# A change to a kernel

A Trainium2 kernel in Tile. Each change is traced through the code before it is run; then its result is given, and at the end why.

## The inputs

From the reference program:

~~~python
D_MODEL = 1024
BATCH = 1
SEQ = 512
DEPTH = 1
GRID_W = 64
CTX_LEN = 256
N_ADA = 6
DIFF_HEADS = 8
DIFF_DH = 64
Q_W = 2 * DIFF_HEADS * DIFF_DH
K_W = 2 * DIFF_HEADS * DIFF_DH
V_W = DIFF_HEADS * 2 * DIFF_DH
ATTN_OUT = V_W
Q_BLK = 128
ROPE_BASE = 10000.0
SGU_CHUNK = 128
SGU_GROUPS = 8
SGU_W = 1024
SGU_GROUP_W = SGU_W // SGU_GROUPS
Z_W = 2 * SGU_W
GATE_W = 2 * D_MODEL
IN_W = Q_W + K_W + V_W + Z_W + GATE_W
PEER_HEADS = 8
PEER_N_KEYS = 128
PEER_N_EXPERTS = PEER_N_KEYS * PEER_N_KEYS
PEER_TOPK = 16
PEER_PK_DIM = 128
PEER_Q_DIM = 2 * PEER_PK_DIM
PEER_BLK = 128
RMS_EPS = 1e-6
kernel_name = 'hybrid_diffattn_sgu_peer_dit_layer'
_drawn_inputs = setup_inputs
def setup_inputs(seed: int = 0) -> dict:
    key = jax.random.key(seed)
    ks = jax.random.split(key, 28)
    D = D_MODEL
    def nrm(k, shape, scale):
        return jax.random.normal(k, shape, jnp.float32) * scale
    return {
        'x': nrm(ks[0], (BATCH, SEQ, D), 1.0),
        'c': nrm(ks[1], (BATCH, D), 1.0),
        'ctx': nrm(ks[2], (BATCH, CTX_LEN, D), 1.0),
        'c_ctx': nrm(ks[3], (D,), 1.0),
        'w_ada': nrm(ks[4], (DEPTH, D, N_ADA * D), 0.2 * D ** -0.5),
        'b_ada': nrm(ks[5], (DEPTH, N_ADA * D), 0.02),
        'g_pre_mix': 1.0 + nrm(ks[6], (DEPTH, D), 0.02),
        'g_post_mix': 1.0 + nrm(ks[7], (DEPTH, D), 0.02),
        'g_pre_ffn': 1.0 + nrm(ks[8], (DEPTH, D), 0.02),
        'g_post_ffn': 1.0 + nrm(ks[9], (DEPTH, D), 0.02),
        'w_in': nrm(ks[10], (DEPTH, D, IN_W), D ** -0.5),
        'b_gate': nrm(ks[11], (DEPTH, GATE_W), 0.02),
        'lambda_q1': nrm(ks[12], (DEPTH, DIFF_DH), 0.1),
        'lambda_k1': nrm(ks[13], (DEPTH, DIFF_DH), 0.1),
        'lambda_q2': nrm(ks[14], (DEPTH, DIFF_DH), 0.1),
        'lambda_k2': nrm(ks[15], (DEPTH, DIFF_DH), 0.1),
        'subln_g': 1.0 + nrm(ks[16], (DEPTH, 2 * DIFF_DH), 0.02),
        'sgu_ln_g': 1.0 + nrm(ks[17], (DEPTH, SGU_W), 0.02),
        'sgu_ln_b': nrm(ks[18], (DEPTH, SGU_W), 0.02),
        'sgu_w': nrm(ks[19], (DEPTH, SGU_GROUPS, SGU_CHUNK, SGU_CHUNK), SGU_CHUNK ** -0.5),
        'sgu_b': 1.0 + nrm(ks[20], (DEPTH, SGU_GROUPS, SGU_CHUNK), 0.02),
        'w_branch_attn': nrm(ks[21], (DEPTH, ATTN_OUT, D), ATTN_OUT ** -0.5),
        'w_branch_sgu': nrm(ks[22], (DEPTH, SGU_W, D), SGU_W ** -0.5),
        'w_out': nrm(ks[23], (DEPTH, D, D), D ** -0.5),
        'peer_w_query': nrm(ks[24], (DEPTH, D, PEER_HEADS * PEER_Q_DIM), D ** -0.5),
        'peer_sub_keys': nrm(ks[25], (DEPTH, 2, PEER_N_KEYS, PEER_PK_DIM), PEER_PK_DIM ** -0.5),
        'peer_u': nrm(ks[26], (DEPTH, PEER_N_EXPERTS, D), D ** -0.5),
        'peer_v': nrm(ks[27], (DEPTH, PEER_N_EXPERTS, D), D ** -0.5),
    }
def setup_inputs(seed=0):
    import zlib
    import numpy as np
    out = dict(_drawn_inputs(seed))
    spreads = {}
    factors = {'g_pre_mix': 6.108,
     'g_post_mix': 7.556,
     'g_pre_ffn': 2.878,
     'g_post_ffn': 8.0,
     'b_gate': 8.0,
     'lambda_q1': 4.827,
     'lambda_k1': 2.951,
     'lambda_q2': 8.0,
     'lambda_k2': 4.675,
     'subln_g': 8.0,
     'sgu_ln_g': 8.0,
     'sgu_ln_b': 8.0,
     'sgu_b': 8.0}
    for name, (base, spread) in spreads.items():
        noise = np.random.default_rng([zlib.crc32(name.encode()), seed]).standard_normal(out[name].shape)
        drawn = base * np.exp(spread * noise) if base else spread * noise
        out[name] = __import__('jax').numpy.asarray(drawn.astype(out[name].dtype))
    for name, factor in factors.items():
        out[name] = (out[name] * factor).astype(out[name].dtype)
    return out
~~~

## The kernel

This version passes the check below. Parts that the changes do not touch are left out, as marked.

~~~python
import math
from collections import deque
from contextlib import ExitStack
import numpy as np
import concourse.bacc as bacc
import concourse.bass as bass
import concourse.tile as tile
from concourse import mybir
from concourse.bass_utils import run_bass_kernel_spmd
from concourse.masks import make_identity
F32 = mybir.dt.float32
F32R = mybir.dt.float32r
BF16 = mybir.dt.bfloat16
I32 = mybir.dt.int32
U32 = mybir.dt.uint32
AF = mybir.ActivationFunctionType
ALU = mybir.AluOpType
AX = mybir.AxisListType
PSUM = bass.MemoryType.PSUM
DRAM = bass.MemoryType.DRAM
P = 128
D = 1024
T = 512
NX = 256
NC_ = 8
NT = 4
GRID_W = 64
TOPK = 16
NH = 8
EPS = 1e-6
LAM_INIT = 0.8 - 0.6 * math.exp(0.0)
NEG = -3.0e38
C_GPM, C_GPOM, C_GPF, C_GPOF, C_ADA, C_GATE, C_SUB = 0, 8, 16, 24, 32, 80, 96
N_COLS = 97
R_C, R_CC, R_LNG, R_LNB, R_SB, R_LAM = 0, 1024, 2048, 3072, 4096, 5120
N_ROWS = 5376
IDX_V, IDX_K, IDX_Q, IDX_ZU, IDX_ZV = 0, 8, 16, 24, 32
IDX_GS, IDX_BS, IDX_GA, IDX_BA, IDX_OUT, IDX_QRY = 40, 48, 56, 64, 72, 80
N_W = 96
NA = 1
NB = NT - NA
TB = NB * P
AHEAD = 3
GCH = 8
NBLK = 128
SPILL = 74
def body(ctx, nc, tc, a, out):
    cp = ctx.enter_context(tc.tile_pool(name="cp", bufs=1))
    sm = ctx.enter_context(tc.tile_pool(name="sm", bufs=4))
    dp = ctx.enter_context(tc.tile_pool(name="dp", bufs=1, space=DRAM))
    wp = ctx.enter_context(tc.tile_pool(name="wp", bufs=3))
    fs = ctx.enter_context(ExitStack())
    fp = fs.enter_context(tc.tile_pool(name="fp", bufs=1))
    hs = ExitStack()
    hp_ = hs.enter_context(tc.tile_pool(name="hp", bufs=1))
    ident = cp.tile([P, P], F32, name="ident")
    make_identity(nc, ident)
    ones = cp.tile([P, P], F32, name="ones")
    nc.vector.memset(ones, 1.0)
    mhalf = cp.tile([P, 1], F32, name="mhalf")
    nc.vector.memset(mhalf, -0.5)
    cols = cp.tile([P, N_COLS], F32, name="cols")
    nc.sync.dma_start(cols, a["cols"])
    xnew_d = dp.tile([NT, P, D], F32, name="xnew_d")
    gS_d = dp.tile([SPILL, P, TB], F32, name="gS_d")
    G_d = dp.tile([NBLK // GCH, P, TB, GCH], F32, name="G_d")
    def rsqrt(o, x, scale, eps):
        n = o.shape[-1]
        nc.vector.tensor_scalar(o, x, scale, eps, op0=ALU.mult, op1=ALU.add)
        nc.gpsimd.tensor_tensor(o, o, mhalf.to_broadcast([P, n]), op=ALU.pow)
    def bcast_row(dst, off, n):
        nc.sync.dma_start(dst, a["rows"][:, off:off + n].to_broadcast([P, n]))
    U_START, U_QRY = (2, 0), ((1, 3), (1, 3))
    n_ahead = SPILL + AHEAD
    EARLY = 4
    plains = [IDX_ZU + g for g in range(EARLY, 8)] + [IDX_GS + n for n in range(5)] + [IDX_GA + n for n in range(4, 8)]
    def plan():
# ... lines 78 to 117 left out
        for b in range(NBLK):
            if b >= SPILL and b + AHEAD < NBLK:
                yield "u", b + AHEAD
            yield "v", b
    order = list(plan())
# ... lines 123 to 128 left out
    RAWS, SPLITS = 4, 3
    state = {"load": 0, "split": 0}
    def w_load(i):
        kind, n = order[i]
        src = {"w": lambda: a["w"][n], "w2": lambda: a["w"][n], "q": lambda: a["w"][n], "a": lambda: a["wada"][n], "u": lambda: a["uT"][n],
               "v": lambda: a["uv"][n * P:(n + 1) * P, D:]}[kind]()
        r = wp.tile([P, D], F32, name="w_raw", tag="w_raw", bufs=RAWS)
        nc.sync.dma_start(r, src)
        raws[i] = r
    def w_split(i):
# ... lines 139 to 144 left out
        else:
            hi = wp.tile([P, D], F32R, name="w_hi", tag="w_hi", bufs=3)
            lo = wp.tile([P, D], F32R, name="w_lo", tag="w_lo", bufs=3)
# ... lines 148 to 152 left out
    def w_low(upto=None):
        while lows and (upto is None or lows[0][0] <= upto):
            i, lo, r, hi = lows.popleft()
            eng = nc.gpsimd if order[i] in on_pool else nc.vector
            eng.tensor_tensor(lo, r, hi.bitcast(F32), op=ALU.subtract)
    def w_ahead(loads, splits):
        while state["load"] < min(loads, len(order)):
            w_load(state["load"])
            state["load"] += 1
        while state["split"] < min(splits, len(order)):
            w_split(state["split"])
            state["split"] += 1
    def w_get(kind, n, splits=SPLITS):
        i = place[kind, n]
        w_ahead(i + RAWS, i + splits)
        w_low(i)
        return ready.pop(i)
    def mm3(ps, lh, ll, rh, rl, first, last):
        nc.tensor.matmul(ps, lh, rh, start=first, stop=False)
        nc.tensor.matmul(ps, lh, rl, start=False, stop=False)
        nc.tensor.matmul(ps, ll, rh, start=False, stop=last)
    hT = [hp_.tile([P, NC_, T], F32R, name=f"hT{k}") for k in range(2)]
    vnat = fp.tile([P, 6, D], F32, name="vnat", tag="big_a")
    zu_d = dp.tile([8, P, T], F32, name="zu_d")
    gs_d = dp.tile([5, P, T], F32, name="gs_d")
    ga_d = dp.tile([8, P, T], F32, name="ga_d")
    rc_d = dp.tile([1, NX], F32, name="rc_d")
    rows_d = dp.tile([4, D], F32, name="rows_d")
    mod = cp.tile([P, 2, 48], F32, name="mod")
    sil = [fp.tile([P, D], F32, name="sil0")]
    att = ExitStack()
    ap_ = att.enter_context(tc.tile_pool(name="attn1", bufs=1))
    hcT = [ap_.tile([P, NC_, NX], F32R, name=f"hcT{k}") for k in range(2)]
    ET = mybir.EngineType
    by_hand = {ET.Pool, ET.DVE, ET.Activation, ET.PE}
    with tc.manual_schedule(engines=by_hand), tc.tile_pool(name="st0", bufs=1) as s0, tc.tile_pool(name="st0w", bufs=4) as s0w:
        xT = s0.tile([P, NC_, T], F32, name="xT")
        cT = s0.tile([P, NC_, NX], F32, name="cT")
        for c in range(0, NC_, 2):
            nc.sync.dma_start(xT[:, c:c + 2], a["xT"][:, c:c + 2])
        sil.append(s0.tile([P, D], F32, name="sil1"))
        bcast_row(sil[0], R_C, D)
        sca = s0.tile([P, 2, 8], F32, name="sca")
        rb = [s0.tile([P, n], F32, name=f"rb{n}") for n in (T, NX)]
        ws, cn = {}, []
        def ada_load(c, k):
            for i in (8 + c, c):
                ws[k, i] = s0w.tile([P, D], F32, name="ada_w", bufs=8)
                nc.sync.dma_start(ws[k, i], a["wada"][i])
# ... lines 202 to 207 left out
        def dots(c, k, parts=(0, 1)):
            for i in [(8 + c, c)[p] for p in parts]:
                junk = s0w.tile([P, D], BF16, name="ada_j", bufs=1)
                nc.vector.scalar_tensor_tensor(junk, ws.pop((k, i)), 1.0, sil[k], op0=ALU.mult, op1=ALU.mult,
                                               accum_out=mod[:, k, i:i + 1])
            if parts == (0,):
                return
            both = mod[:, k, c:16:8]
            nc.vector.tensor_tensor(both, both, cols[:, C_ADA + c:C_ADA + 16:8], op=ALU.add)
            nc.vector.scalar_tensor_tensor(sca[:, k, c:c + 1], mod[:, k, 8 + c:9 + c], 1.0, cols[:, C_GPM + c:C_GPM + c + 1],
                                           op0=ALU.add, op1=ALU.mult)
        def modulate(c, k):
            src, dst = ((xT, hT), (cT, hcT))[k]
            nc.vector.scalar_tensor_tensor(src[:, c], src[:, c], sca[:, k, c:c + 1], rb[k], op0=ALU.mult, op1=ALU.mult)
            nc.scalar.activation(dst[0][:, c], src[:, c], AF.Identity, bias=mod[:, k, c:c + 1])
        def modulate_low(c, k):
            src, dst = ((xT, hT), (cT, hcT))[k]
            nc.vector.scalar_tensor_tensor(dst[1][:, c], src[:, c], mod[:, k, c:c + 1], dst[0][:, c].bitcast(F32),
                                           op0=ALU.add, op1=ALU.subtract)
        with tc.tile_pool(name="ps0", bufs=1, space=PSUM) as ps0:
            ssq = rb[0]
            for c in range(NC_):
# ... lines 230 to 232 left out
                sq = s0w.tile([P, T], F32, name="sq", bufs=3)
                nc.scalar.activation(sq, xT[:, c], AF.Square)
                nc.vector.tensor_tensor(ssq, ssq, sq, op=ALU.add)
            pss = ps0.tile([P, NT], F32, name="pss")
# ... lines 237 to 239 left out
            rx = s0.tile([P, NT], F32, name="rx")
# ... lines 241 to 244 left out
            pr = ps0.tile([P, T], F32, name="prb")
# ... lines 246 to 255 left out
        for i in range(2):
            cn.append(vnat[:, NT + i])
            nc.sync.dma_start(cn[i], a["ctx"][i])
        def ctx_norm():
            rc = s0.tile([P, 2], F32, name="rc")
            for i in range(2):
                nc.scalar.activation(cn[i], cn[i], AF.Square, accum_out=rc[:, i:i + 1])
            rsqrt(rc, rc, 1.0 / D, EPS)
            nc.sync.dma_start(rc_d.rearrange("o (i p) -> p (o i)", p=P), rc)
        with tc.tile_pool(name="psv", bufs=1, space=PSUM) as psv:
            def v_part(kind, src, tiles, row0, ahead):
                pv = [psv.tile([P, 512], F32, name=f"pv{i}") for i in range(2 * tiles)]
# ... lines 268 to 304 left out
            def chain_ctx(c):
                if c + 2 < NC_:
                    ada_load(c + 2, 1)
                if c + 1 < NC_:
                    dots(c + 1, 1)
                modulate(c, 1)
                modulate_low(c, 1)
            def early(g):
                wh, wl = w_get("w", IDX_ZU + g)
                w_low()
                ps = psv.tile([P, 512], F32, name=f"pv{4 + g % 4}")
                for c in range(NC_):
                    w = slice(c * P, c * P + P)
                    mm3(ps, wh[:, w], wl[:, w], hT[0][:, c], hT[1][:, c], c == 0, c == NC_ - 1)
                chain_ctx(g)
                o = s0w.tile([P, T], F32, name="sq", bufs=3)
                nc.scalar.activation(o, ps, AF.Copy)
                nc.sync.dma_start(zu_d[g], o)
            def ahead_ctx(c):
                w_low()
                if c + EARLY < NC_:
                    chain_ctx(c + EARLY)
# ... lines 327 to 332 left out
    onat = fp.tile([P, NT, D], F32, name="onat", tag="big_b")
    with att, tc.tile_pool(name="at1", bufs=1) as a1, tc.tile_pool(name="at2", bufs=2) as a2, \
            tc.tile_pool(name="pss", bufs=1, space=PSUM) as pss, \
            tc.tile_pool(name="psp", bufs=2, space=PSUM) as psp, tc.tile_pool(name="psb", bufs=1, space=PSUM) as psb:
        lamr = a1.tile([P, 256], F32, name="lamr")
        bcast_row(lamr, R_LAM, 256)
        ld = a1.tile([P, 64], F32, name="ld")
        le = a1.tile([P, 2], F32, name="le")
# ... lines 341 to 344 left out
        nlam = a1.tile([P, 1], F32, name="nlam")
        nc.vector.tensor_tensor(nlam, le[:, 1:2], le[:, 0:1], op=ALU.subtract)
        nc.vector.tensor_scalar_add(nlam, nlam, -LAM_INIT)
        ropeC = a1.tile([P, T], F32, name="ropeC")
        nc.sync.dma_start(ropeC, a["rope"][0])
        ropeS = a1.tile([P, T], F32, name="ropeS")
        nc.sync.dma_start(ropeS, a["rope"][1])
        ENG_QR = nc.gpsimd
        ENG_KR = nc.vector
        ENG_QL = nc.gpsimd
        ENG_KL = nc.vector
# ... lines 356 to 358 left out
        def hi_lo(hi, lo, src, eng=nc.vector):
            nc.scalar.activation(hi, src, AF.Copy)
            eng.tensor_tensor(lo, src, hi.bitcast(F32), op=ALU.subtract)
        def proj(j):
            ks[j] = a2.tile([P, 2, 2, T + NX], F32R, name="ks")
            for part in (2, 0, 1):
# ... lines 365 to 367 left out
                ps = psp.tile([P, 512], F32, name="ps_proj")
# ... lines 369 to 377 left out
                raw = a2.tile([P, T], F32, name="rp_raw")
                nc.scalar.activation(raw, ps, AF.Copy)
                sw = a2.tile([P, T], F32, name="rp_sw", bufs=1)
# ... lines 381 to 386 left out
        def parts(j, part, ps):
# ... lines 388 to 398 left out
            qs[j] = a2.tile([P, 2, T], F32R, name="qs")
            ql = a2.tile([P, T], F32R, name="ql", bufs=1)
# ... lines 401 to 404 left out
        def plain(w, dst):
            wh, wl = w_get("w", w)
            ps = psp.tile([P, 512], F32, name="ps_proj")
            for c in range(NC_):
                w = slice(c * P, c * P + P)
                mm3(ps, wh[:, w], wl[:, w], hT[0][:, c], hT[1][:, c], c == 0, c == NC_ - 1)
            o = a2.tile([P, T], F32, name="plain")
            nc.scalar.activation(o, ps, AF.Copy)
            nc.sync.dma_start(dst, o)
        places = [zu_d[g] for g in range(EARLY, 8)] + [gs_d[n] for n in range(5)] + [ga_d[n] for n in range(4, 8)]
        more = iter(zip(plains, places))
        def scores(j, t):
            ps = pss.tile([P, 2, T + NX], F32, name="ps_s")
# ... lines 418 to 423 left out
            mx = sm.tile([P, 2], F32, name="mx")
            nc.vector.reduce_max(mx, ps, axis=AX.X)
            nc.vector.tensor_scalar_mul(mx, mx, -0.125)
            E = a2.tile([P, 2, T + NX], F32, name="E")
            z = sm.tile([P, 2], F32, name="z", bufs=10)
# ... lines 429 to 431 left out
            rz = sm.tile([P, 2], F32, name="rz", bufs=10)
            nc.vector.reciprocal(rz, z)
            w = sm.tile([P, 1], F32, name="wz")
# ... lines 435 to 438 left out
        def av_t(j, t, E, rz):
            pt = psb.tile([P, 6, P], F32, name="ps_t", bufs=1)
            for k in range(6):
                nc.tensor.transpose(pt[:, k], E[:, 0, k * P:k * P + P], ident)
            aT = a2.tile([P, 6, P], F32, name="aT")
            nc.scalar.activation(aT[:, 0:3], pt[:, 0:3], AF.Copy)
            nc.vector.tensor_copy(aT[:, 3:6], pt[:, 3:6])
            return j, t, aT, rz
        def av(j, t, aT, rz):
            if t == 0:
                st["o"] = psb.tile([P, NT, P], F32, name="ps_o", bufs=1)
                st["ss"] = sm.tile([P, NT], F32, name="o_ss", bufs=2)
                st["rz"] = sm.tile([P, NT], F32, name="o_rz", bufs=2)
# ... lines 452 to 455 left out
            junk = a2.tile([P, P], F32, name="o_j")
            nc.scalar.activation(junk, po[:, t], AF.Square, scale=rz[:, 0:1], accum_out=st["ss"][:, t:t + 1])
            if t == NT - 1:
                r = sm.tile([P, NT], F32, name="o_r", bufs=2)
# ... lines 460 to 468 left out
        AV_AT = 1.4
        PER = 6.6
# ... lines 471 to 497 left out
    mg = [fp.tile([P, NC_, T], F32R, name="mg0", tag="big_a"), None]
    with tc.tile_pool(name="sg1", bufs=1) as s1, tc.tile_pool(name="sg2", bufs=2) as s2:
        vln = s1.tile([P, NT, D], F32, name="vln", tag="x16")
        lng = s1.tile([P, D], F32, name="lng")
        lnb = s1.tile([P, D], F32, name="lnb")
        sgb = s1.tile([P, 8, P], F32, name="sgb")
        wsT = s1.tile([P, 8, P], F32, name="wsT")
        big = [s1.tile([P, NC_, T], F32R, name=f"sT{k}", tag=f"big{k}") for k in range(2)]
        with tc.tile_pool(name="pz", bufs=1, space=PSUM) as pzp, tc.tile_pool(name="pu", bufs=2, space=PSUM) as pu:
            us = {}
            def z_u(g):
                us[g] = s2.tile([P, T], F32, name="u_g", bufs=3)
                nc.sync.dma_start(us[g], zu_d[g])
                nc.scalar.activation(us[g], us[g], AF.Gelu)
            LN_POOL = 0
            ZU = 2
            zs = s1.tile([P, NT, 2], F32, name="zs")
            def ada_late(i):
                w = w_get("a", i)
                junk = s2.tile([P, D], BF16, name="ad_j", bufs=1)
                nc.vector.scalar_tensor_tensor(junk, w, 1.0, sil[0], op0=ALU.mult, op1=ALU.mult,
                                               accum_out=mod[:, 0, i:i + 1])
            for half in range(2):
                pz = [pzp.tile([P, 512], F32, name=f"pz{t}") for t in range(NT)]
# ... lines 522 to 542 left out
            for t in range(NT):
                v = vln[:, t]
                s = sm.tile([P, 1], F32, name="ln_s")
                nc.vector.tensor_tensor(s, zs[:, t, 0:1], zs[:, t, 1:2], op=ALU.add)
                nc.vector.tensor_scalar_mul(s, s, -1.0 / D)
                junk = s2.tile([P, D], BF16, name="ln_j", bufs=1)
                ss = sm.tile([P, 1], F32, name="ln_ss")
# ... lines 550 to 555 left out
            def product(w, src, name):
                wh, wl = w_get("w", w)
                pg = pu.tile([P, T], F32, name=name)
                for c in range(NC_):
                    w = slice(c * P, c * P + P)
                    mm3(pg, wh[:, w], wl[:, w], src[0][:, c], src[1][:, c], c == 0, c == NC_ - 1)
                return pg
            def gate_logits(k, n, away=None):
                pg = product((IDX_GS, IDX_GA)[k] + n, hT, "ps_g")
                g = gates[k, n] = s2.tile([P, T], F32, name="gate", bufs=5)
                nc.scalar.activation(g, pg, AF.Copy)
                if away is not None:
                    nc.sync.dma_start(away, gates.pop((k, n)))
            def gate(k, n, away):
                if (k, n) not in gates:
                    gates[k, n] = s2.tile([P, T], F32, name="gate", bufs=5)
                    nc.sync.dma_start(gates[k, n], away[n])
                b = C_GATE + 8 * (1 - k) + n
                nc.scalar.activation(gates[k, n], gates[k, n], AF.Sigmoid, bias=cols[:, b:b + 1])
                return gates.pop((k, n))
            def mix(g):
                u = us.pop(g)
                pm = pu.tile([P, NT, P], F32, name="ps_m")
                for t in range(NT):
                    nc.tensor.matmul(pm[:, t], vln[:, t, g * P:g * P + P], wsT[:, g], start=True, stop=True)
                m = s2.tile([P, NT, P], F32, name="m_g", bufs=1)
                nc.vector.tensor_tensor(m, pm, sgb[:, g:g + 1].to_broadcast([P, NT, P]), op=ALU.add)
                mf = m.rearrange("p a b -> p (a b)")
                nc.vector.tensor_tensor(mf, mf, u, op=ALU.mult)
                nc.scalar.activation(big[0][:, g], mf, AF.Copy)
                nc.vector.tensor_tensor(big[1][:, g], mf, big[0][:, g].bitcast(F32), op=ALU.subtract)
# ... lines 587 to 594 left out
            msgu = s1.tile([P, NC_, T], F32, name="msgu", tag="x16")
# ... lines 596 to 600 left out
            oT = [s1.tile([P, NC_, T], F32R, name=f"oT{k}", tag=f"big{k}") for k in range(2)]
            subg = s1.tile([P, 1], F32, name="subg")
            nc.vector.tensor_scalar_mul(subg, cols[:, C_SUB:C_SUB + 1], 1.0 - LAM_INIT)
            for j in range(NH):
                po = pu.tile([P, T], F32, name="ps_ot", tag="ps_m")
# ... lines 606 to 610 left out
            mg[1] = fp.tile([P, NC_, T], F32R, name="mg1", tag="big_b")
# ... lines 612 to 625 left out
            pm = pu.tile([32, P], F32, name="pm_rows", tag="ps_m")
            nc.tensor.transpose(pm, m[:, 16:48], ident)
            mrow = s2.tile([32, P], F32, name="mrow", bufs=1)
# ... lines 629 to 631 left out
    late = ctx.enter_context(tc.tile_pool(name="late", bufs=1, side="right"))
    h2B = [late.tile([P, NC_, TB], F32R, name=f"h2B{k}") for k in range(2)]
    h2A = [late.tile([P, D], F32, name=f"h2A{t}") for t in range(NA)]
    eidx = late.tile([P, NA, P], I32, name="eidx")
    gate = late.tile([P, NT, P], F32, name="gate")
    psu = ctx.enter_context(tc.tile_pool(name="psu", bufs=2, space=PSUM))
    ctx.enter_context(tc.manual_schedule(engines=by_hand))
    with tc.tile_pool(name="o1", bufs=1) as o1, tc.tile_pool(name="o2", bufs=2) as o2:
        rowt = {}
        for i, k in enumerate(("gg1", "sh2", "gsc2")):
            t = o1.tile([P, D], F32, name=f"row_{k}")
            nc.sync.dma_start(t, rows_d[i:i + 1].to_broadcast([P, D]))
            rowt[k] = t
        RING = 2
        for c in range(RING, NC_):
            dest["w", IDX_OUT + c] = [o1.tile([P, D], F32R, name=f"wo{c}{k}") for k in range(2)]
        with tc.tile_pool(name="py", bufs=1, space=PSUM) as pyp:
            y, xt, yn, ss = {}, {}, {}, {}
            wo = []
            def product_y(c, tiles):
                wh, wl = wo[c]
                for t in tiles:
                    q = slice(t * P, t * P + P)
                    for half in range(2):
                        r = slice(half * 512, half * 512 + 512)
                        mm3(y[t][:, r], mg[0][:, c, q], mg[1][:, c, q], wh[:, r], wl[:, r], c == 0, c == NC_ - 1)
            def norm_y(t):
                xt[t] = o2.tile([P, D], F32, name="x_nat")
                nc.sync.dma_start(xt[t], a["x"][t])
                yn[t] = o2.tile([P, D], F32, name="yn", bufs=NB) if t < NB else h2A[t - NB]
                r1 = sm.tile([P, 1], F32, name="r1")
                nc.scalar.activation(yn[t], y[t], AF.Square, accum_out=r1)
                rsqrt(r1, r1, 1.0 / D, EPS)
                nc.vector.scalar_tensor_tensor(yn[t], y.pop(t), r1, rowt["gg1"], op0=ALU.mult, op1=ALU.mult)
            def x_new(t):
                nc.vector.tensor_tensor(xt[t], xt[t], yn[t], op=ALU.add)
                nc.sync.dma_start(xnew_d[t], xt[t])
                ss[t] = sm.tile([P, 1], F32, name="ss2")
                nc.scalar.activation(yn[t], xt[t], AF.Square, accum_out=ss[t])
                rsqrt(ss[t], ss[t], 1.0 / D, EPS)
            def norm_h2(t):
                nc.vector.scalar_tensor_tensor(yn[t], xt[t], ss[t], rowt["gsc2"], op0=ALU.mult, op1=ALU.mult)
                nc.vector.tensor_tensor(yn[t], yn[t], rowt["sh2"], op=ALU.add)
            def turn_h2(t):
                pt = pyp.tile([P, NC_, P], F32, name="ps_h2t", tag=f"py{1 + t % 2}")
                for c in range(NC_):
                    nc.tensor.transpose(pt[:, c], yn[t][:, c * P:c * P + P], ident)
                q = slice(t * P, t * P + P)
                nc.scalar.activation(h2B[0][:, :, q], pt, AF.Copy)
                nc.vector.tensor_tensor(h2B[1][:, :, q], pt, h2B[0][:, :, q].bitcast(F32), op=ALU.subtract)
            for t in range(2):
                y[t] = pyp.tile([P, D], F32, name=f"py{t}")
            for c in range(NC_):
                wo.append(w_get("w", IDX_OUT + c, 2 if c == NC_ - 1 else SPLITS))
                product_y(c, range(2))
            for t in range(2):
                norm_y(t)
                x_new(t)
            for t in range(2, NT):
                y[t] = pyp.tile([P, D], F32, name="py2" if t == 2 else "py3", tag=f"py{2 if t == 2 else 0}")
                for c in range(NC_):
                    product_y(c, [t])
                if t == 2:
                    norm_h2(0)
                    norm_h2(1)
                    norm_y(2)
                    x_new(2)
                    norm_h2(2)
            w_ahead(place["u", 1] + RAWS, place["u", 1] + 2)
            for t in range(NB):
                turn_h2(t)
            norm_y(NT - 1)
            x_new(NT - 1)
            norm_h2(NT - 1)
    fs.close()
    ring = ctx.enter_context(tc.tile_pool(name="ring", bufs=AHEAD + 2))
    ge = ctx.enter_context(tc.tile_pool(name="ge", bufs=1))
    acc = [ge.tile([P, D], F32, name=f"acc{t}") for t in range(NA)]
    def u_pass(b, w=None):
        wh, wl = w or w_get("u", b)
        ps = psu.tile([P, TB], F32, name="ps_u")
        for c in range(NC_):
            w = slice(c * P, c * P + P)
            mm3(ps, wh[:, w], wl[:, w], h2B[0][:, c], h2B[1][:, c], c == 0, c == NC_ - 1)
        g = ring.tile([P, TB], F32, name="gS")
        nc.scalar.activation(g, ps, AF.Gelu)
        if b < SPILL:
            nc.sync.dma_start(gS_d[b], g)
            return None
        return g
    def gelu_back(b):
        if gS[b] is None:
            gS[b] = ring.tile([P, TB], F32, name="gS")
            nc.sync.dma_start(gS[b], gS_d[b])
    LEAD = 3
    ADV_Q = (2.2, 4.4)
    PICKS_G, PICKS_V = 0.16, 0.26
    RESERVE = 2
    UA = 1
    UB = 1
    G_TO = 42
    G_FROM = 10
    steps = [(t, k) for t in range(NB, NT) for k in range(P)]
    n_steps = len(steps)
    coming, dots_, pend = [], [], []
    def fetch(t, k):
        g = ge.tile([P, 2 * D], F32, name="uv", bufs=LEAD + 2)
        nc.gpsimd.indirect_dma_start(out=g, out_offset=None, in_=a["uv"],
                                     in_offset=bass.IndirectOffsetOnAxis(ap=eidx[:, t - NB, k:k + 1], axis=0))
        return t, k, g
    def dot(t, k, g):
        act = sm.tile([P, 1], F32, name="act")
        junk = ge.tile([P, D], BF16, name="dj")
        nc.vector.scalar_tensor_tensor(junk, g[:, :D], 1.0, h2A[t - NB], op0=ALU.mult, op1=ALU.mult, accum_out=act)
        return t, k, g, act
    def gelus():
        while dots_:
            t, k, g, act = dots_.pop(0)
            nc.scalar.activation(act, act, AF.Gelu)
            nc.scalar.activation(act, act, AF.Copy, scale=gate[:, t, k:k + 1])
            pend.append((t, k, g, act))
    def accumulate(t, k, g, act):
        if k == 0:
            nc.vector.tensor_scalar_mul(acc[t - NB], g[:, D:], act)
        else:
            nc.vector.scalar_tensor_tensor(acc[t - NB], g[:, D:], act, acc[t - NB], op0=ALU.mult, op1=ALU.add)
    def gather_end():
        gelus()
        while pend:
            accumulate(*pend.pop(0))
    def gather_step():
        if len(dots_) + len(pend) > 1:
            gather_end()
        if len(coming) == LEAD or (coming and not steps):
            dots_.append(dot(*coming.pop(0)))
        if steps:
            coming.append(fetch(*steps.pop(0)))
    def gather_to(share):
        while steps and n_steps - len(steps) < n_steps * share:
            gather_step()
    gS = {}
    with tc.tile_pool(name="k1", bufs=1, side="right") as k1:
        iota_i = k1.tile([P, P], I32, name="iota_i")
        nc.gpsimd.iota(iota_i, pattern=[[1, P]], base=0, channel_multiplier=0)
        iota = k1.tile([P, P], F32, name="iota")
        nc.vector.tensor_copy(iota, iota_i)
        iota16 = k1.tile([P, TOPK // 2, 2], BF16, name="iota16")
        nc.vector.tensor_copy(iota16, iota[:, :TOPK].rearrange("p (a b) -> p a b", b=2))
        keysT = k1.tile([P, 2, P], F32, name="keysT")
        nc.sync.dma_start(keysT, a["keysT"])
        val = [k1.tile([P, 16, TOPK], F32, name=f"val{t}") for t in range(NT)]
        idx = [k1.tile([P, 16, TOPK], U32, name=f"idx{t}") for t in range(NT)]
        rq = [k1.tile([P, 16], F32, name=f"rq{t}") for t in range(NT)]
        S = {}
        def top16(v, ix, src, n):
            rp = k1.tile([P, P], F32, name="rp", bufs=2)
            nc.vector.max(v[:, 0:8], src)
            nc.vector.match_replace(rp[:, :n], v[:, 0:8], src, NEG)
            nc.vector.max(v[:, 8:16], rp[:, :n])
            nc.vector.max_index(ix[:, 0:8], v[:, 0:8], src)
            nc.vector.max_index(ix[:, 8:16], v[:, 8:16], rp[:, :n])
        def sides(n, t):
            s = S.pop((n, t))
            for i in range(4):
                top16(val[t][:, n * 4 + i], idx[t][:, n * 4 + i], s[:, i], P)
                yield 1.1
        def merge(t, pool, ef):
            v = val[t].rearrange("p (h s) k -> p h s k", s=2)
            nc.vector.tensor_tensor(val[t], val[t], rq[t].unsqueeze(2).to_broadcast([P, 16, TOPK]), op=ALU.mult)
            cand = k1.tile([P, NH, 112], F32, name="cand")
            for lo, n0, n1, o in ((0, 4, 16, 0), (4, 12, 4, 64)):
                nc.vector.tensor_tensor(
                    cand[:, :, o:o + n0 * n1].rearrange("p h (i j) -> p h i j", j=n1),
                    v[:, :, 0, lo:lo + n0].unsqueeze(3).to_broadcast([P, NH, n0, n1]),
                    v[:, :, 1, 0:n1].unsqueeze(2).to_broadcast([P, NH, n0, n1]), op=ALU.add)
            yield 1.5
            best = k1.tile([P, NH, TOPK], F32, name="best")
            pos = k1.tile([P, NH, TOPK], U32, name="pos")
            for h in range(NH):
                top16(best[:, h], pos[:, h], cand[:, h], 112)
                yield 1.0
            g = gate[:, t].rearrange("p (h k) -> p h k", h=NH)
            nc.vector.tensor_tensor(g, best, best[:, :, 0:1].to_broadcast([P, NH, TOPK]), op=ALU.subtract)
            ij = k1.tile([P, 2, NH, TOPK], F32, name="ij")
            t0 = k1.tile([P, NH, TOPK], U32, name="t0")
            t1 = k1.tile([P, NH, TOPK], F32, name="t1")
            nc.vector.tensor_scalar(t0, pos, 4, None, op0=ALU.logical_shift_right)
            nc.vector.tensor_copy(t1, t0)
            nc.vector.tensor_scalar(t0, pos, 2, None, op0=ALU.logical_shift_right)
            nc.vector.tensor_copy(ij[:, 1], t0)
            nc.vector.scalar_tensor_tensor(ij[:, 0], ij[:, 1], -12.0, t1, op0=ALU.add, op1=ALU.max)
            yield 1.1
            nc.vector.tensor_scalar(t1, ij[:, 0], 4.0, 48.0, op0=ALU.mult, op1=ALU.add)
            nc.vector.scalar_tensor_tensor(t1, ij[:, 0], 16.0, t1, op0=ALU.mult, op1=ALU.min)
            nc.vector.tensor_copy(ij[:, 1], pos)
            nc.vector.tensor_tensor(ij[:, 1], ij[:, 1], t1, op=ALU.subtract)
            idxb = k1.tile([P, 16, TOPK], BF16, name="idxb")
            nc.vector.tensor_copy(idxb, idx[t])
            ij2 = k1.tile([P, 2, NH * TOPK, 2], BF16, name="ij2")
            nc.vector.tensor_copy(ij2, ij.rearrange("p s h k -> p s (h k)").unsqueeze(3).to_broadcast([P, 2, NH * TOPK, 2]))
            yield 1.1
            nc.scalar.activation(g, g, AF.Exp)
            for p in range(2):
                eq = pool.tile([P, NH, TOPK, TOPK], BF16, name="eq", bufs=1)
# ... lines 836 to 847 left out
                if p == 0:
                    z = sm.tile([P, NH], F32, name="gz")
# ... lines 850 to 853 left out
            if t >= NB:
                e = k1.tile([P, NH, TOPK], F32, name="e")
# ... lines 856 to 859 left out
        def next_u(w=None):
            if nu[0] < n_ahead:
                gS[nu[0]] = u_pass(nu[0], w)
                nu[0] += 1
        efs, done = {}, set()
        todo = deque(), deque()
        def rest(t):
            efs[t] = k1.tile([P, 2, NH, TOPK], F32, name="ef", bufs=2)
            yield from merge(t, k1, efs[t])
            done.add(t)
        def advance(us):
            while us > 0 and any(todo):
                q = todo[0] or todo[1]
                d = next(q[0], None)
                if d is None:
                    q.popleft()
                else:
                    us -= d
            return any(todo)
        with tc.tile_pool(name="pq", bufs=1, space=PSUM) as pq, \
                tc.tile_pool(name="kq", bufs=2, side="right") as k2:
            for _ in range(U_START[0]):
                next_u()
            hA = [[k2.tile([P, NC_, P], F32R, name=f"hA{t}{k}", bufs=1) for k in range(2)] for t in range(NA)]
            for t in range(NA):
                for half in range(2):
                    pT = pq.tile([P, 4, P], F32, name="ps_hA", tag=("ps_qT", "ps_sc")[half])
# ... lines 887 to 892 left out
            def h2T(k, c, t):
                return h2B[k][:, c, t * P:t * P + P] if t < NB else hA[t - NB][k][:, c]
            def scores_of(n, qn, tiles):
                ready_q = None
                for t in tiles + [None]:
                    if ready_q is not None:
                        u, qT = ready_q
                        psc = pq.tile([P, 4, P], F32, name="ps_sc")
                        for i in range(4):
                            nc.tensor.matmul(psc[:, i], qT[:, i], keysT[:, i % 2], start=True, stop=True)
                        S[n, u] = k1.tile([P, 4, P], F32, name="S", bufs=6)
                        nc.scalar.activation(S[n, u], psc, AF.Copy)
                        todo[0].append(sides(n, u))
                        if n == 3:
                            todo[1].append(rest(u))
                    if t is not None:
                        pT = pq.tile([P, 4, P], F32, name="ps_qT")
                        for i in range(4):
                            nc.tensor.transpose(pT[:, i], qn[t][:, i], ident)
                        qT = k2.tile([P, 4, P], F32, name="qT")
                        nc.scalar.activation(qT, pT, AF.Copy)
                        ready_q = t, qT
                        for i in range(4):
                            junk = k2.tile([P, P], F32, name=f"qj{i % 2}", bufs=1)
                            ss = rq[t][:, n * 4 + i:n * 4 + i + 1]
                            nc.scalar.activation(junk, qn[t][:, i], AF.Square, accum_out=ss)
                        if n == 3:
                            nc.gpsimd.tensor_scalar(rq[t], rq[t], 1.0 / P, EPS, op0=ALU.mult, op1=ALU.add)
                            nc.gpsimd.tensor_tensor(rq[t], rq[t], mhalf.to_broadcast([P, 16]), op=ALU.pow)
                    yield
            behind = iter(())
            for k, (kind, tiles) in enumerate((("q", [NB, 0]), ("w", [1, 2]))):
                for n in range(4):
                    ps = {t: pq.tile([P, 512], F32, name=f"ps_q{i}{n % 2}") for i, t in enumerate(tiles)}
                    for c2 in range(4):
                        wh, wl = w_get(kind, IDX_QRY + n * 4 + c2)
                        for cc in range(2):
                            c = c2 * 2 + cc
                            r = slice(cc * 512, cc * 512 + 512)
                            for t in tiles:
                                mm3(ps[t], h2T(0, c, t), h2T(1, c, t), wh[:, r], wl[:, r], c == 0, c == NC_ - 1)
                        next(behind, None)
                        advance(ADV_Q[k])
                        if c2 in U_QRY[k]:
                            next_u()
                    qn = {}
                    for t in tiles:
                        qn[t] = k2.tile([P, 4, P], F32, name="qn", bufs=4)
                        nc.scalar.activation(qn[t], ps[t].rearrange("p (a b) -> p a b", b=P), AF.Copy)
                    behind = scores_of(n, qn, tiles)
            for i, _ in enumerate(behind):
                if i < 2:
                    next_u()
        with tc.tile_pool(name="pg", bufs=3, space=PSUM) as pgp, tc.tile_pool(name="k2", bufs=2, side="right") as k2:
            stg = {}
            PAIR = [P, 8, P // 2, 2]
            iota2 = k2.tile([P, P // 2, 2], BF16, name="iota2", bufs=1)
            nc.vector.tensor_copy(iota2, iota.rearrange("p (a b) -> p a b", b=2))
            pks, oas, obs, eqs = {}, {}, {}, {}
            def picks_of(t):
                while t not in pks:
                    while t not in done:
                        advance(1.0)
                    ef = efs.pop(t)
                    pt = pgp.tile([P, 3, P], F32, name="ps_pk", bufs=1)
                    for k in range(2):
                        nc.tensor.transpose(pt[:, k], ef[:, k].rearrange("p h k -> p (h k)"), ident)
                    nc.tensor.transpose(pt[:, 2], gate[:, t], ident)
                    pk = k2.tile([P, 4, P, 2], BF16, name="pk")
                    nc.scalar.activation(pk[:, 0:3], pt.unsqueeze(3).to_broadcast([P, 3, P, 2]), AF.Copy)
                    g3 = k2.tile([P, P], F32, name="g_rest")
                    nc.vector.tensor_tensor(g3, pt[:, 2], pk[:, 2, :, 0], op=ALU.subtract)
                    nc.vector.tensor_copy(pk[:, 3], g3.unsqueeze(2).to_broadcast([P, P, 2]))
                    nc.vector.tensor_tensor(g3, g3, pk[:, 3, :, 0], op=ALU.subtract)
                    pks[t] = pk, g3
                return pks[t]
            def per_token(pk, k, o):
                return pk[:, k, o * 8:o * 8 + 8].unsqueeze(2).to_broadcast(PAIR)
            def pairs(x):
                return x.rearrange("p t (a b) -> p t a b", b=2)
            def one_hots_a(t, o):
                oa = oas[t, o] = k2.tile([P, 8, P], BF16, name="oh_a")
                nc.vector.tensor_tensor(pairs(oa), iota2.unsqueeze(1).to_broadcast(PAIR), per_token(picks_of(t)[0], 1, o),
                                        op=ALU.is_equal)
            def one_hots_e(t, o):
                eqs[t, o] = eq = k2.tile([P, 8, P], BF16, name="oh_e")
                nc.vector.tensor_tensor(pairs(eq), iota2.unsqueeze(1).to_broadcast(PAIR), per_token(picks_of(t)[0], 0, o),
                                        op=ALU.is_equal)
            def one_hots_b(t, o):
                pk, eq = picks_of(t)[0], eqs.pop((t, o))
                ob = k2.tile([P, 3, 8, P], BF16, name="oh_b")
                obs[t, o] = ob, eq
                for k in range(2):
                    nc.vector.tensor_tensor(pairs(ob[:, k]), pairs(eq), per_token(pk, 2 + k, o), op=ALU.mult)
            def last_part(t, o):
                ob, eq = obs[t, o]
                for i in range(8):
                    nc.scalar.activation(ob[:, 2, i], eq[:, i], AF.Copy, scale=picks_of(t)[1][:, o * 8 + i:o * 8 + i + 1])
            def gate_matrix(t, o):
                oa, (ob, _) = oas.pop((t, o)), obs.pop((t, o))
                if o % 2 == 0:
                    stg[0] = k2.tile([P, NBLK // GCH, 16, GCH], F32, name="stg")
                for q in range(2):
                    pG = pgp.tile([P, 4, P], F32, name="ps_G")
                    for i in range(4):
                        for k in range(3):
                            nc.tensor.matmul(pG[:, i], oa[:, q * 4 + i], ob[:, k, q * 4 + i], start=k == 0, stop=k == 2)
                    tt = o % 2 * 8 + q * 4
                    nc.scalar.activation(stg[0][:, :, tt:tt + 4].rearrange("p c t g -> p t c g"),
                                         pG.rearrange("p t (c g) -> p t c g", g=GCH), AF.Copy)
                if o % 2:
                    tt = t * P + o // 2 * 16
                    nc.sync.dma_start(G_d[:, :, tt:tt + 16].rearrange("c p t g -> p c (t g)"),
                                      stg[0].rearrange("p c t g -> p c (t g)"))
            batches = [(t, o) for t in range(NB) for o in range(16)]
            while 0 not in done:
                advance(4.0)
                next_u()
            for _ in range(UA):
                next_u()
            one_hots_a(*batches[0])
            one_hots_e(*batches[0])
            one_hots_b(*batches[0])
            last_part(*batches[0])
            one_hots_e(*batches[1])
            hold[0] = True
            for _ in range(UB):
                next_u()
            for i, (t, o) in enumerate(batches):
                if i + 1 < len(batches):
                    one_hots_b(*batches[i + 1])
                    one_hots_a(*batches[i + 1])
                gate_matrix(t, o)
                w = w_get("u", nu[0]) if nu[0] < n_ahead - RESERVE else None
                if i + 1 < len(batches):
                    last_part(*batches[i + 1])
                gelus()
                if w is not None:
                    next_u(w)
                advance(2.2)
                gather_end()
                if i >= G_FROM:
                    gather_to(PICKS_G * (i + 1 - G_FROM) / (G_TO - G_FROM) if i < G_TO else 0)
                w_low()
                if i + 2 < len(batches):
                    one_hots_e(*batches[i + 2])
            advance(1000.0)
            while nu[0] < n_ahead:
                next_u()
    with tc.tile_pool(name="e1", bufs=2, side="right") as e1, \
            tc.tile_pool(name="po", bufs=1, space=PSUM) as pop:
        gg2 = e1.tile([P, D], F32, name="gg2", bufs=1)
        def finish(t, src, xn):
            ss = sm.tile([P, 2], F32, name="ss3")
            junk = e1.tile([P, D], BF16, name="dj2", bufs=1)
            halves = [slice(h * 512, h * 512 + 512) for h in range(2)]
            for h in range(2):
                nc.scalar.activation(junk[:, halves[h]], src[:, halves[h]], AF.Square, accum_out=ss[:, h:h + 1])
            r = sm.tile([P, 1], F32, name="r3")
            nc.vector.tensor_tensor(r, ss[:, 0:1], ss[:, 1:2], op=ALU.add)
            rsqrt(r, r, 1.0 / D, EPS)
            o = e1.tile([P, D], F32, name="fin")
            for h in halves:
                nc.vector.scalar_tensor_tensor(o[:, h], src[:, h], r, gg2[:, h], op0=ALU.mult, op1=ALU.mult)
                (nc.gpsimd if h is halves[0] else nc.vector).tensor_tensor(o[:, h], o[:, h], xn[:, h], op=ALU.add)
                nc.sync.dma_start(out[t][:, h], o[:, h])
        def x_back(t):
            xn = e1.tile([P, D], F32, name="xne", bufs=NT)
            nc.sync.dma_start(xn, xnew_d[t])
            return xn
        po = [pop.tile([P, D], F32, name=f"po{t}") for t in range(NB)]
        Gc = {}
        def g_load(c):
            if c < NBLK // GCH:
                Gc[c] = e1.tile([P, TB, GCH], F32, name="Gc")
                nc.sync.dma_start(Gc[c], G_d[c])
        def a_hi(b):
            at = e1.tile([P, TB], F32, name="at")
            nc.vector.tensor_tensor(at, gS.pop(b), Gc[b // GCH][:, :, b % GCH], op=ALU.mult)
            ah = e1.tile([P, TB], F32R, name="ah", bufs=3)
            nc.scalar.activation(ah, at, AF.Copy)
            return at, ah
        def a_lo(at, ah):
            al = e1.tile([P, TB], F32R, name="al", bufs=3)
            nc.vector.tensor_tensor(al, at, ah.bitcast(F32), op=ALU.subtract)
            return ah, al
        def v_pass(b, wh, wl, ah, al, ts, halves=range(2)):
            for t in ts:
                q = slice(t * P, t * P + P)
                for half in halves:
                    r = slice(half * 512, half * 512 + 512)
                    mm3(po[t][:, r], ah[:, q], al[:, q], wh[:, r], wl[:, r], b == 0, b == NBLK - 1)
        TAIL, tail = 2, []
        w_low()
        hold[0] = True
        for b in range(NBLK):
            if b == 0:
                gelu_back(0)
                gelu_back(1)
                g_load(0)
                parts = a_lo(*a_hi(0))
            if b + 2 < NBLK:
                gelu_back(b + 2)
            u_w = None
            if b >= SPILL and b + AHEAD < NBLK:
                u_w = w_get("u", b + AHEAD)
            else:
                v_w = w_get("v", b)
            ah, al = parts
            gelus()
            nxt = None
            if b + 1 < NBLK:
                if (b + 1) % GCH == 0:
                    g_load((b + 1) // GCH)
                nxt = a_hi(b + 1)
            w_low()
            if nxt is not None:
                parts = a_lo(*nxt)
            if u_w is not None:
                gS[b + AHEAD] = u_pass(b + AHEAD, u_w)
                v_w = w_get("v", b)
            if b == NBLK // 2:
                nc.sync.dma_start(gg2, rows_d[3:4].to_broadcast([P, D]))
            if b < NBLK - TAIL:
                v_pass(b, *v_w, ah, al, range(NB))
            else:
                tail.append((b, *v_w, ah, al))
            gather_end()
            if b < SPILL:
                gather_to(PICKS_G + PICKS_V * (b - 3) / (SPILL - 4))
            else:
                gather_to(PICKS_G + PICKS_V + (1 - PICKS_G - PICKS_V) * (b + 1 - SPILL) / (NBLK - SPILL - 7))
            if not steps and coming:
                gather_step()
            w_low()
            if b == NBLK - 2:
                while coming:
                    gather_step()
                gather_end()
                xn = [x_back(t) for t in range(NT)]
                for t in range(NB, NT):
                    finish(t, acc[t - NB], xn[t])
        for t in range(NB):
            for half in range(2):
                for args in tail:
                    v_pass(*args, [t], [half])
            finish(t, po[t], xn[t])
def rope_tables():
    f = np.float32
    inv = (f(10000.0) ** (-np.arange(16, dtype=f) / f(16))).astype(f)
    t = np.arange(T)
    rows, cols = (t // GRID_W).astype(f), (t % GRID_W).astype(f)
    tab = np.zeros((2, P, T), f)
    for p in range(P):
        pos = rows if (p % 64) < 32 else cols
        ang = (pos * inv[p % 16]).astype(f)
        tab[0, p] = np.cos(ang)
        s = np.sin(ang)
        tab[1, p] = -s if (p % 32) < 16 else s
    return tab
def kernel(x, c, ctx, c_ctx, w_ada, b_ada, g_pre_mix, g_post_mix, g_pre_ffn, g_post_ffn,
# ... lines 1154 to 1156 left out
    A = np.asarray
    x, ctx = A(x)[0], A(ctx)[0]
    w_in, w_out = A(w_in)[0], A(w_out)[0]
    def col(v):
        return A(v).reshape(-1, P).T
    def coltiles(w):
        n = w.shape[1] // P
        return w.reshape(8, P, n, P).transpose(2, 1, 0, 3).reshape(n, P, D)
    def rowhalves(w):
        n = w.shape[1] // 512
        return w.reshape(4, 2, P, n, 512).transpose(3, 0, 2, 1, 4).reshape(4 * n, P, D)
# ... lines 1168 to 1173 left out
    ins = {
        "x": x.reshape(NT, P, D),
        "ctx": ctx.reshape(2, P, D),
        "xT": x.T.reshape(NC_, P, T).transpose(1, 0, 2),
        "ctxT": ctx.T.reshape(NC_, P, NX).transpose(1, 0, 2),
        "cols": np.concatenate([col(g_pre_mix[0]), col(g_post_mix[0]), col(g_pre_ffn[0]), col(g_post_ffn[0]),
                                col(b_ada[0]), col(b_gate[0]), col(subln_g[0])], axis=1),
# ... lines 1181 to 1192 left out
    for name, arr in ins.items():
        arr = np.ascontiguousarray(arr)
        arrays["in_" + name] = arr
        aps[name] = nc.dram_tensor("in_" + name, arr.shape, mybir.dt.from_np(arr.dtype), kind="ExternalInput").ap()
    o = nc.dram_tensor("out_0", (NT, P, D), F32, kind="ExternalOutput").ap()
# ... lines 1198 to 1202 left out
~~~

## The check

Each version is built for the chip and then run in the instruction-level simulator with its race detector on. The run must end, and the outputs must be finite and agree with the reference within bounds. A version can fail by a data race, a semaphore race, a deadlock, NaN or inf, wrong values, a read of memory that it has not written, or a refusal by the build. The simulator fills memory that was never written with NaN and refuses most reads of bytes that still belong to an earlier tile. Tile gives a tile its slot at its first write; tiles of one tag take their slots in the order in which the code first writes them, while other ready work may be reordered; a deadlock over slots is found when the kernel is built.

## Change 1, to the kernel above

~~~diff
--- before.py
+++ after.py
@@ -704,7 +704,7 @@
             x_new(NT - 1)
             norm_h2(NT - 1)
     fs.close()
-    ring = ctx.enter_context(tc.tile_pool(name="ring", bufs=AHEAD + 2))
+    ring = ctx.enter_context(tc.tile_pool(name="ring", bufs=AHEAD + 4))
     ge = ctx.enter_context(tc.tile_pool(name="ge", bufs=1))
     acc = [ge.tile([P, D], F32, name=f"acc{t}") for t in range(NA)]
     def u_pass(b, w=None):
@@ -1037,6 +1037,8 @@
                 if i + 2 < len(batches):
                     one_hots_e(*batches[i + 2])
             advance(1000.0)
+            gelu_back(0)
+            gelu_back(1)
             while nu[0] < n_ahead:
                 next_u()
     with tc.tile_pool(name="e1", bufs=2, side="right") as e1, \
@@ -1087,8 +1089,6 @@
         hold[0] = True
         for b in range(NBLK):
             if b == 0:
-                gelu_back(0)
-                gelu_back(1)
                 g_load(0)
                 parts = a_lo(*a_hi(0))
             if b + 2 < NBLK:
~~~

### Trace

1. Hunk 1: pool `ring`, tag `gS`, goes from `AHEAD + 2` = 5 to `AHEAD + 4` = 7 slots of [P, 384] F32, 1536 B each: 7680 B becomes 10752 B, +3072 B per partition. Hunk 2: `gelu_back(0)` and `gelu_back(1)` are issued after `advance(1000.0)`, before `while nu[0] < n_ahead`. Hunk 3: the same two calls leave the `b == 0` branch. The buffers are `gS_d[0]`, `gS_d[1]` (DRAM) and two `gS` slots. No PSUM bank or shape changes.

2. Do the moved calls find what they need? `gelu_back(b)` does something only if `gS[b] is None`. The entries 0 and 1 come from `for _ in range(U_START[0]): next_u()`, where `u_pass` ends in `nc.sync.dma_start(gS_d[b], g)` and `return None` for b < 74. Keys exist, values are None, and both DRAM blocks have a writer earlier in the code. The read-after-write on the DRAM tile is a Tile dependency on the completion semaphore. The Trainium skill's page on DMA says queue order alone would not order such a pair; here the order comes from that tracked edge.

3. Slots, run by hand. n_ahead = 74 + 3 = 77. In the batches `w_get("u", nu[0])` runs only while nu < 75, so block 74 may already be held. After the two loads, blocks 0, 1 and 74 are live. The loop adds 75 and 76: five live, two of seven free. If spilled blocks remain before 74, each needs a slot only until its DMA out ends, and at least two are left for them.

4. V phase, b = 0: `a_hi(0)` pops block 0, and `gelu_back(2)` brings the live blocks to six at most before the multiply ends. Middle trip, b = 40: blocks 41 and 42 with 74, 75, 76, five. At b = 71: 72, 73, 74, 75, 76. At b = 74, `u_pass(77)` joins 75 and 76. The last trips take no further slot. Seven slots cover each, so no cycle over slots appears.

5. Does the earlier load meet another user? The key is popped only by `a_hi(0)` and `a_hi(1)`, which read the same tile objects. The removed lines carried no hand-written wait. The operands, DRAM to SBUF in F32 on `nc.sync`, are unchanged.

6. Space: does +3072 B fit where `k1` and the second `k2` are both open? Pools live there, bytes per partition, unpadded:
   - `cp`: 512 + 512 + 4 + 388 + 384 = 1800.
   - `wp`: `w_raw` 4 × 4096, `w_hi` 3 × 4096, `w_lo` 3 × 4096 = 40960.
   - `late`: 24576 + 4096 + 512 + 2048 = 31232.
   - `ge`: `acc0` 4096, `uv` 5 × 8192 = 40960, `dj` 2048 = 47104.
   - `ring`: 10752.
   These give 131848.

7. `k1`: iotas and `keysT` 512 + 512 + 32 + 1024 = 2080; `val`, `idx`, `rq` 4096 + 4096 + 256 = 8448; `rp` 1024; `cand` 3584; `best`, `pos` 1024; `ij` 1024; `t0`, `t1` 1024; `idxb` 512; `ij2` 1024; `eq` 4096; `e` 512; `ef` 2048; `S` 6 × 2048 = 12288. Sum 38688.

8. Second `k2`: `iota2` 256; `pk` 2 × 2048; `g_rest` 2 × 512; `oh_a` 2 × 2048; `oh_e` 2 × 2048; `oh_b` 2 × 6144; `stg` 2 × 8192. Sum 42240. Running total 131848 + 38688 + 42240 = 212776.

9. `sm`, visible tags: mx 32, z 80, rz 80, wz 16, o_ss, o_rz and o_r 96, ln_s and ln_ss 32, r1 16, ss2 16, act 16, gz 128, ss3 32, r3 16 = 560. Total 213336 B.

10. The Trainium skill's SBUF page gives 224 KiB active less 16 KiB of DMA scratch, about 208 KiB = 212992 B. The new total is 344 B over with no padding at all; small tiles rounded to 32 B raise `sm` to 2112 and the excess to about 2 KB. With five slots the sums are 210264 unpadded and about 212000 padded, both inside, in agreement with the passing version. Tiles in the omitted lines of `merge` could only add.

11. Other phases: with `kq` (21504 B) in place of 42240 there is ample room, and `e1` needs about 67.6 KB where 80.9 KB was taken. Only the gate-matrix phase overflows.

12. Ordering, slots and values of the moved loads hold. The deeper ring overfills SBUF while `k1` and `k2` are open, and this would be met at the build before anything runs. The remaining doubt is the "about" in the usable size. The forecast is a refusal for lack of space.

Verdict before the run: the build refuses it (chance of passing: 13 in 100).

### Result

The version was refused by the build.

~~~text
ValueError: Not enough space for pool "k2" with 41.25 kb per partition, max_allocated=0 in MemoryType.SB. There was 39.1875 kb per partition left
  Pool allocated at kernel.py:946
  line 1198, in kernel: with tile.TileContext(nc) as tc, ExitStack() as es:
~~~

## Trying a fix

Step 10 found this fault: the second `k2` asks 41.25 kb where 39.1875 kb is left, 2.0625 kb short. Each `gS` slot in `ring` holds 1.5 kb, so dropping one slot is too little. Both added slots must go; the moved loads need neither.

~~~diff
--- before.py
+++ after.py
@@ -705,5 +705,5 @@
             norm_h2(NT - 1)
     fs.close()
-    ring = ctx.enter_context(tc.tile_pool(name="ring", bufs=AHEAD + 4))
+    ring = ctx.enter_context(tc.tile_pool(name="ring", bufs=AHEAD + 2))
     ge = ctx.enter_context(tc.tile_pool(name="ge", bufs=1))
     acc = [ge.tile([P, D], F32, name=f"acc{t}") for t in range(NA)]
~~~

Five slots return 3 kb, leaving 42.1875 kb for the 41.25 kb pool. The early loads hold two slots; a spilled block before 74 frees its own after its store, and blocks 74, 75 and 76 fill the other three. Block 2 then takes the slot that `a_hi(0)` frees, as before the change. The remaining risk is a slot cycle from the new order of first writes, which would need strict rotation; the passing version's order already excludes that. Chance of passing: 91 in 100.

The patched version passed the check.

The run confirms that the space fault is gone, and that the early loads of blocks 0 and 1 pass with five slots; the patched version was not run on a chip. The patch cures the fault and keeps the moved loads, but gives up the deeper `ring`. "Both added slots must go" is too strong: one added slot could stay if 576 B came from elsewhere, such as a `bufs` count in `k1` or the second `k2`.

## Why change 1 failed

The rule that decides the case is that a pool's bytes per partition must fit in what the pools still open leave. The tile sizes come from the code, and the usable size of about 208 KiB from the Trainium skill's SBUF page. Before the change, five `gS` slots protected these lines: the second `k2` then fitted with 960 B to spare, less than a single further slot.

On a chip. The build refuses this version, so no program exists and nothing reaches a chip.

The trace in hindsight. The forecast was right. Step 10 decided it, on the sums of steps 6 to 9. Step 10's unpadded excess is 344 B; with `sm` rounded to 2112 B it becomes 1896 B, and the real shortage is 2112 B, so "about 2 KB" holds. Part of the last 216 B is padding of other small tiles, such as `mhalf` and `cols`. The doubt over "about" in the usable size is settled: the overflow is real. The refused version never ran, but the patched version ran the moved loads of steps 2, 3 and 5 and passed. It did so with five slots, so step 4's count for seven slots was not tested; with five, a load that would be the sixth live block waits until `a_hi` has read one. Steps 3 and 6 also lean on the left-out `plan` and `w_split`, without harm to the finding.

To carry over. When a change adds slots to a pool or makes its tiles larger, add up in bytes, with small tiles padded, every pool that is open together with it at the fullest phase, and compare the sum with the usable size, about 208 KiB per partition.
